# A change to a kernel

A Trainium2 kernel in Tile. Each change is traced through the code before it is run; then its result is given, and at the end why.

## The inputs

From the reference program:

~~~python
D_MODEL = 1024
BATCH = 1
SEQ = 512
DEPTH = 1
HG_WIDTH = D_MODEL // 2
HG_HEAD_DIM = 128
HG_HEADS = HG_WIDTH // HG_HEAD_DIM
ML_WIDTH = D_MODEL - HG_WIDTH
ML_V_DIM = 128
ML_HEADS = ML_WIDTH // ML_V_DIM
ML_QK_DIM = ML_V_DIM // 2
D_MIX = HG_WIDTH + ML_WIDTH
CONV_WIDTH = 4
D_FF = 2816
CHUNK = 64
EPS = 1e-6
SPLIT_SIZES = (HG_WIDTH, HG_WIDTH, HG_WIDTH, HG_WIDTH,
               ML_HEADS * ML_QK_DIM, ML_HEADS * ML_QK_DIM,
               ML_WIDTH, ML_WIDTH,
               ML_HEADS, ML_HEADS)
D_IN = 4 * HG_WIDTH + 2 * ML_HEADS * ML_QK_DIM + 2 * ML_WIDTH + 2 * ML_HEADS
kernel_name = "hymba_hgrn2_mlstm_macaron_sandwich"
_drawn_inputs = setup_inputs
def setup_inputs(seed: int = 0) -> dict:
    key = jax.random.key(seed)
    ks = jax.random.split(key, 16)
    nrm = jax.random.normal
    gate_bias = jnp.concatenate([
        0.1 * nrm(ks[8], (DEPTH, ML_HEADS)),
        jnp.linspace(3.0, 6.0, ML_HEADS)[None, :] + 0.1 * nrm(ks[9], (DEPTH, ML_HEADS))], axis=-1)
    return {
        "x": nrm(ks[0], (BATCH, SEQ, D_MODEL), jnp.float32),
        "norm_pre": 1.0 + 0.05 * nrm(ks[1], (DEPTH, 3, D_MODEL)),
        "norm_post": 1.0 + 0.05 * nrm(ks[2], (DEPTH, 3, D_MODEL)),
        "ffn1_w_in": nrm(ks[3], (DEPTH, D_MODEL, 2 * D_FF)) * D_MODEL ** -0.5,
        "ffn1_w_out": nrm(ks[4], (DEPTH, D_FF, D_MODEL)) * D_FF ** -0.5,
        "w_mix_in": nrm(ks[5], (DEPTH, D_MODEL, D_IN)) * D_MODEL ** -0.5,
        "conv_w": nrm(ks[6], (DEPTH, CONV_WIDTH, 2 * ML_HEADS * ML_QK_DIM)) * CONV_WIDTH ** -0.5,
        "conv_b": 0.02 * nrm(ks[7], (DEPTH, 2 * ML_HEADS * ML_QK_DIM)),
        "mlstm_gate_bias": gate_bias,
        "hgrn_lb_logits": 0.5 * nrm(ks[10], (DEPTH + 1, HG_WIDTH)),
        "hgrn_norm": 1.0 + 0.05 * nrm(ks[11], (DEPTH, HG_WIDTH)),
        "mlstm_norm": 1.0 + 0.05 * nrm(ks[12], (DEPTH, ML_WIDTH)),
        "w_mix_out": nrm(ks[13], (DEPTH, D_MIX, D_MODEL)) * D_MIX ** -0.5,
        "ffn2_w_in": nrm(ks[14], (DEPTH, D_MODEL, 2 * D_FF)) * D_MODEL ** -0.5,
        "ffn2_w_out": nrm(ks[15], (DEPTH, D_FF, D_MODEL)) * D_FF ** -0.5,
    }
def setup_inputs(seed=0):
    import zlib
    import numpy as np
    out = dict(_drawn_inputs(seed))
    spreads = {}
    factors = {'conv_b': 4.876}
    for name, (base, spread) in spreads.items():
        noise = np.random.default_rng([zlib.crc32(name.encode()), seed]).standard_normal(out[name].shape)
        drawn = base * np.exp(spread * noise) if base else spread * noise
        out[name] = __import__('jax').numpy.asarray(drawn.astype(out[name].dtype))
    for name, factor in factors.items():
        out[name] = (out[name] * factor).astype(out[name].dtype)
    return out
~~~

## The kernel

This version passes the check below. Parts that the changes do not touch are left out, as marked.

~~~python
from collections import deque
from contextlib import ExitStack, contextmanager
import concourse.bass as bass
import concourse.tile as tile
from concourse import mybir
from concourse.masks import make_identity
F32 = mybir.dt.float32
F32R = mybir.dt.float32r
AF = mybir.ActivationFunctionType
ALU = mybir.AluOpType
PSUM = bass.MemoryType.PSUM
P = 128
T = 512
D = 1024
FF = 2816
NT = T // P
ND = D // P
NF = FF // P
EPS = 1e-6
RAW, WBUF, PAD, LATE, NEXT, FRONT, STEP = 3, 4, 128, 112, 64, 96, 16
PAIRS = NF // 2
HALF = T // 2
KH = ND // 2
QUARTER = 256
FILL = (6, 5, 2, 2)
NH = 4
W = 512
# ... lines 28 to 33 left out
HEADS = [("c1", 0), ("c3", 0), ("c2", 0), ("c4", 0), ("p1", 1), ("e1", 0), ("e3", 0)]
HEADS += [("e2", 0), ("p1", 2), ("p2", 1), ("e4", 0), ("p2", 2)]
ORDER = HEADS + [("p5", 1), ("p5", 2), ("p6", 1), ("p6", 2), ("p3", 1), ("p7", 1), ("p3", 2), ("p4", 1), ("p7", 2)]
for _t in range(HEAD, PAIRS):
    if _t == FILLED:
        ORDER += [("p1", _t), ("p5", _t), ("p4", _t - 1), ("p2", _t), ("p6", _t), ("p1", _t + 1), ("p3", _t), ("p7", _t)]
    else:
        ORDER += [("p1", _t)] * (_t != FILLED + 1) + [("p5", _t), ("p4", _t - 1)] + [(p, _t) for p in ("p6", "p2", "p3", "p7")]
# ... lines 42 to 48 left out
SUMS = {0: (("p1", 0), ("p2", 0)), 1: (("p1", 1), ("p6", 0))}
for _r in range(2, PAIRS):
    _s, _t, _n = SEQ[_r - 1], SEQ[_r], [t for t in SEQ[_r + 1 : _r + 2] if t not in ONCE]
    SUMS[_t] = (("p3", _s) if _t in ONCE else ("p1", _t)), ("p4", _s)
# ... lines 53 to 55 left out
    else:
        ORDER2 += [("p6", _t)] + ([("p1", t) for t in _n] if _t in ONCE else [("p2", _t)])
    ORDER2 += [("p3", _t)] + [("p1", t) for t in _n if _t not in ONCE] + [("p7", _t)]
# ... lines 59 to 66 left out
LAST, APART, TWICE = {"f1": 4, "f2": 2}, (5, 7, 9), (5, 9)
# ... lines 68 to 72 left out
LIES = {"any": (0, -16, -80, 48), "mix": (-16, 0, -80, 48), "out": (-80, 48, 0, -16)}
class Load:
    def __init__(self, key, src, a, b, ring="raw", depth=3, ahead=3, group=None):
        self.key, self.src, self.a, self.b, self.ring, self.depth, self.ahead = key, src, a, b, ring, depth, ahead
        self.group = group
class Item:
    def __init__(self, key, loads, rows=None, adds=(), dst=None, sums=False):
        self.key, self.loads, self.rows, self.adds, self.dst, self.sums = key, loads, rows, adds, dst, sums
        self.reads = {key, *(k for pair in adds for k in pair)}
class Layer:
    def __init__(self, ctx, tc, aps):
        self.tc, self.nc = tc, tc.nc
        self.__dict__.update(aps)
        nc = self.nc
        pool = lambda name, **kw: ctx.enter_context(tc.tile_pool(name=name, bufs=1, **kw))
        self.cp, self.wp, self.sp, self.psp = pool("cp"), pool("wp"), pool("sp"), pool("psp", space=PSUM)
        self.uid, self.hold = 0, ()
        self.wt, self.free, self.slot = None, deque(), {}
        self.ident = self.cp.tile([P, P], F32, name="ident")
        make_identity(nc, self.ident)
# ... lines 93 to 100 stand in the diff
        self.prm = self.cp.tile([P, 36], F32, name="prm")
        self.dram = dram = ctx.enter_context(tc.tile_pool(name="sums", bufs=1, space=bass.MemoryType.DRAM))
        self.sums_of = {
            (f, h, k2): dram.tile([P, 4, QUARTER], F32, name=f"{f}sums{h}_{k2}")
            for f in ("f1", "f2") for h in range(2) for k2 in OUT[f][h] if k2 in QUARTERED[f][h]
        }
    def nm(self, s):
        self.uid += 1
        return f"{s}_{self.uid}"
    def ps(self):
        return self.psp.tile([P, 512], F32, tag="ps", bufs=8, name=self.nm("ps"))
    def col(self, n=1):
        return self.sp.tile([P, n], F32, tag=f"col{n}", bufs={1: 12}.get(n, 4), name=self.nm("col"))
    def gain(self, tag, row):
        g = self.cp.tile([P, D], F32, tag=tag, bufs=1, name=self.nm(tag))
        self.nc.sync.dma_start(g, row.broadcast_to([P, D]))
# ... lines 117 to 122 left out
        self.row = self.hf[:, 14:16, :].rearrange("p a t -> p (a t)")
# ... lines 124 to 126 left out
    def gain_row(self, row, h):
        v = slice(512 * h, 512 * h + 512)
# ... lines 129 to 135 left out
    def spin(self, n, x):
        for _ in range(n):
            self.nc.tensor.matmul(self.spare[:, :P], x, x, start=True, stop=True)
    def mm3(self, ps, sh, sl, mh, ml, start, stop, **kw):
        mm = self.nc.tensor.matmul
        mm(ps, sh, mh, start=start, stop=False, **kw)
        mm(ps, sh, ml, start=False, stop=False, **kw)
        mm(ps, sl, mh, start=False, stop=stop, **kw)
    def xop(self, k, part, t0, t1):
        q = self.xq[2 * (t0 // HALF) + k // KH]
        return q[:, part, k % KH, t0 % HALF : (t1 - 1) % HALF + 1]
    def weights(self, items):
# ... lines 148 to 150 left out
        for n, it in enumerate(self.items):
# ... lines 152 to 159 left out
        for ld in order:
            ring = rings.setdefault(ld.ring, [])
            before = ring[-ld.depth] if len(ring) >= ld.depth else None
            at = -1 if before is None else users[before.key][-1]
            ats[ld] = max(at, users[ld.key][0] - ld.ahead, ats[ring[-1]] if ring else -1)
            ring.append(ld)
            if ld.group is not None:
                latest[ld.group] = max(latest.get(ld.group, -1), at)
# ... lines 168 to 171 left out
    def load_due(self, n):
        lds = self.due.pop(n, ())
        for ld in lds:
            pool = self.wp if ld.ring == "raw" else self.hpool
# ... lines 176 to 186 left out
    def load(self, ld):
        self.loaded = self.nc.sync.dma_start(self.raw[ld.key], ld.src)
        if ld.key[:2] == ("f1", "out"):
            self.loaded1 = self.loaded
    def lie(self, kind):
        used = [o for _, o, _ in self.slot.values()]
        at = LIES[kind]
        first = 1 + (kind == "out")
        tries = [(n, d) for n in self.free for d in (at[:first] if n < 2 else at[first - 1 :: -1])]
        for n, d in tries + [(n, d) for d in at[first:] for n in self.free]:
            o = FRONT + 2 * D * n + d
            if o + 2 * D <= self.wt.shape[1] and all(abs(o - a) >= 2 * D for a in used):
                return n, o
    def split(self):
# ... lines 201 to 203 left out
        _, a, b = raw.shape
        if it.dst:
            w = it.dst()
        else:
            if self.wt is None:
                self.wt = self.wp.tile([P, 2 * D * WBUF + FRONT + PAD], F32R, name="w")
# ... lines 210 to 213 left out
            w = self.wt[:, o : o + 2 * D].rearrange("p (b k t) -> p b k t", b=2, k=a)
            self.slot[id(w)] = n, o, w
        hi, lo = self.both(w)
        if it.sums:
            raw, hi, lo = (self.flat(v)[:, QUARTER:] for v in (raw, hi, lo))
        self.ready.append((w, it.dst is not None))
        rows = it.rows
        if rows is None:
            nc.scalar.copy(hi, raw)
            yield
            self.low = nc.vector.tensor_tensor(lo, raw, hi.bitcast(F32), op=ALU.subtract)
        else:
            for j in range(a):
                nc.scalar.activation(hi[:, j], raw[:, j], AF.Copy, scale=rows[:, j : j + 1])
            yield
            for j in range(a):
                nc.vector.scalar_tensor_tensor(
                    lo[:, j], raw[:, j], rows[:, j : j + 1], hi[:, j].bitcast(F32), op0=ALU.mult, op1=ALU.subtract
                )
        with self.behind(*self.hold):
            for out, other in it.adds:
                o, c = self.raw[out], self.raw[other]
                late = out[1] >= (HEAD if out[0] == "f1" else 1)
                added = (nc.vector if late else nc.gpsimd).tensor_tensor(o, o, c, op=ALU.add)
# ... lines 238 to 241 left out
        yield
# ... lines 243 to 249 left out
    def place(self, t, o):
        return t[:, o : o + 2 * D].rearrange("p (b k t) -> p b k t", b=2, k=KH)
    def feed(self, most=WBUF):
        while self.items and self.alive + sum(not own for _, own in self.ready) < most:
            for _ in self.split():
# ... lines 255 to 264 left out
            self.free.append(self.slot.pop(id(w))[0])
    def rpow(self, ss, a, b):
        nc = self.nc
        n = ss.shape[1]
        m, r = self.col(n), self.col(n)
        nc.gpsimd.tensor_scalar(m, ss, a, b, op0=ALU.mult, op1=ALU.add)
        nc.gpsimd.tensor_tensor(r, m, self.nhalf[:, :n], op=ALU.pow)
        return r
    def turn(self, src, h):
        pt = self.ps()
        for c in range(4):
# ... lines 276 to 288 stand in the diff
        dst = self.xh[h][:, :, :, v]
        yield
        self.nc.scalar.copy(dst[:, 0], pv)
        yield
# ... lines 293 to 298 stand in the diff
        v = slice((i % 2) * P, (i % 2 + 1) * P)
        f = [x[:, :, v] for x in self.xf]
        sub = lambda out, a, b: nc.vector.tensor_tensor(out, a, b, op=ALU.subtract)
        hi = lambda dst, src: nc.scalar.copy(dst[0][:, :, v], src)
        lo = lambda dst, src: sub(dst[1][:, :, v], src, dst[0][:, :, v].bitcast(F32))
        p1, p0 = self.turn(src, 1), self.turn(src, 0)
        a22 = self.hf[:, 10 + i, :].rearrange("p (c t) -> p c t", c=KH)
        s1, s2, s3, s4 = self.left["e1"], self.sq[0], self.sq[2], self.sq[1]
        a21, two = self.left["e1"], self.left["e2"]
        if not self.second:
            hi(a21, p0)
        hi(two, p1)
        nc.scalar.copy(a22, p1)
        if not self.second:
            lo(a21, p0)
        self.lowed = lo(two, p1)
        yield
        sub(p1, p0, a22)
        sub(p0, p0, f[0])
        hi(s3, p0)
        lo(s3, p0)
        yield
        sub(p0, f[0], p1)
        hi(s1, p1)
        lo(s1, p1)
        yield
        hi(s2, p0)
        sub(p1, f[1], p0)
        lo(s2, p0)
        yield
        hi(s4, p1)
        lo(s4, p1)
# ... lines 331 to 340 stand in the diff
            next(self.gs[-1])
    def junk(self):
        return self.sp.tile([P, 512], F32, tag="junk", bufs=1, name=self.nm("junk"))
    def rms(self, parts, scale=1.0, n=2):
        nc = self.nc
        s2 = 1.0 / (scale * scale)
        b = s2 * EPS
        for h in range(n):
            ss, m = self.col(), self.col()
            out = self.junk()[:, : parts[h].shape[1]]
            self.square = nc.scalar.activation(out, parts[h], AF.Square, accum_out=ss)
            nc.gpsimd.tensor_scalar(m, ss, s2 / D, b, op0=ALU.mult, op1=ALU.add)
            b = m
            yield
        r = self.col()
        self.pow = nc.gpsimd.tensor_tensor(r, b, self.nhalf[:, :1], op=ALU.pow)
        yield r
    def pre(self, i, g, turned=False):
        r, xn = self.root(i, turned)
# ... lines 360 to 362 left out
    def root(self, i, turned=False):
        x = self.xs[:, i, :]
        parts = [x[:, :512], x[:, 512:]]
        *_, r = self.rms(parts[::-1] if turned else parts)
        if i % 2:
            xn = self.hf[:, 16:18, :].rearrange("p a t -> p (a t)")
        else:
            xn = self.sp.tile([P, D], F32, tag="xn", bufs=1, name=self.nm("xn"))
        return r, xn
    def scaled(self, i, g, r, xn, h):
        v = slice(512 * h, 512 * h + 512)
        scaled = self.nc.vector.scalar_tensor_tensor(xn[:, v], self.xs[:, i, v], r, g[:, v], op0=ALU.mult, op1=ALU.mult)
        self.normed = [self.square, scaled]
    def post0(self, pieces, g, scale):
        y, parts = self.st("y"), []
        rms = self.rms(parts, scale, 2 * len(pieces))
        for ps, v in pieces:
            parts.append(ps)
            next(rms)
            self.nc.vector.tensor_tensor(y[:, v], ps, g[:, v], op=ALU.mult)
        return y, parts, rms
    def post1(self, i, y, parts, rms, pieces, g, out=None):
        nc = self.nc
        for ps, v in pieces:
            parts.append(ps)
            next(rms)
            o = ps if out is None else out[:, v]
            nc.vector.tensor_tensor(o, ps, g[:, 512 + v.start : 512 + v.stop], op=ALU.mult)
        r = next(rms)
        late = (1, pieces[0][0] if out is None else out)
        turned, added = out is None and i == NT - 1, None
        for h, v in (late, (0, y)) if turned else ((0, y), late):
            x = self.xs[:, i, 512 * h : 512 * h + 512]
            with self.behind(*[added] * (turned and added is not None)):
                added = nc.vector.scalar_tensor_tensor(x, v, r, x, op0=ALU.mult, op1=ALU.add)
        self.added = [self.square, added]
    @contextmanager
    def behind(self, *instructions):
        with ExitStack() as stack:
            for i in instructions:
                stack.enter_context(self.tc.issue_after(i.ins))
            yield
    def last(self, mm, ys, pieces, g, after, trans, head, out=lambda i: ()):
# ... lines 406 to 414 left out
    def in_mm(self, ps, w, t0, t1):
        hs = [(t, t + HALF) for t in range(t0, t1, HALF)]
        for k in range(ND):
            self.in_k(ps, w, k, hs)
    def in_k(self, ps, w, k, hs):
        mm = self.nc.tensor.matmul
        for n, (a, b) in enumerate(((0, 0), (0, 1), (1, 0))):
            for m, (u0, u1) in enumerate(hs):
                mm(
                    ps[:, u0:u1], w[:, a, k, :], self.xop(k, b, u0, u1),
                    start=k + n + m == 0, stop=k == ND - 1 and n == 2, skip_group_check=True,
                )
    def head_pass(self, t, m):
        if t == len(self.head):
            self.head.append((self.pull(), self.ps()))
        (w, ps), (a, b) = self.head[t], ((0, 0), (0, 1), (1, 0))[m]
        for k in range(ND):
            self.nc.tensor.matmul(
                ps[:, :HALF], w[:, a, k, :], self.xop(k, b, 0, HALF), start=m + k == 0, stop=m == 2 and k == ND - 1
            )
    def head4(self, trans, scaled):
        self.head = []
        lows = [self.low]
        self.full_split()
        with self.behind(*lows, self.low):
            scaled(2, 0)
        with self.behind(self.added[0]):
            self.full_split()
            with self.behind(self.low):
# ... lines 444 to 453 left out
    def open_ffn(self, ctx, second=False):
# ... lines 455 to 458 left out
        self.xf = [self.hf[:, j : j + 2, :].rearrange("p a (b t) -> p (a b) t", t=HALF) for j in (NF - 4, NF - 2)]
        sq = [hp.tile([P, 2 * D + PAD], F32R, tag="s", bufs=3, name=self.nm("sq")) for _ in range(3)]
        self.sq = [self.both(self.place(t, LATE)) for t in sq]
        xq = [self.both(x) for x in self.xh]
        self.stay = [self.place(t, NEXT) for t in sq]
        self.left = {"p1": xq[0], "p2": xq[1], "p4": xq[3], "p5": xq[2], "p6": self.sq[0], "p7": self.sq[2], "p3": self.sq[1]}
        self.left.update({"c1": xq[0], "c2": xq[1], "c3": xq[0], "c4": xq[1]})
        self.left.update({"e1": xq[2], "e2": xq[3], "e3": xq[2], "e4": xq[3]})
        self.gs, self.held, self.copies = [], {}, []
        self.hs, self.bank, self.later, self.u, self.had = deque(), {}, deque(), {}, set()
    def prod(self, p, t, feed=True):
# ... lines 470 to 472 left out
        into = {"p2": "p1", "p4": "p5", "c2": "c1", "c4": "c3", "e2": "e1", "e4": "e3"}.get(p, p)
        if p == "p3" and t >= self.filled:
            into = "p6"
        ps = self.bank[into, t] = self.bank.get((into, t)) or self.ps()
# ... lines 477 to 494 left out
        had, bank, nc = self.had, self.bank, self.nc
# ... lines 496 to 545 left out
        for _ in range(4):
# ... lines 547 to 551 left out
        for _ in range(2):
# ... lines 553 to 680 left out
        for _ in self.split():
# ... lines 682 to 717 left out
        self.nc.vector.tensor_tensor(lo, src, hi.bitcast(F32), op=ALU.subtract)
    def h_tile(self, k2, dst=None):
        hi, lo = dst or self.s_place()
        src = self.hf[:, 2 * k2 : 2 * k2 + 2, :]
        self.two_parts(hi, lo, src)
        return hi, lo
    def h_quarters(self, k2, n=None):
        src = self.by_chunk(k2)
        once = lambda pool, tag, bufs, o: pool.tile([P, D], F32R, tag=tag, bufs=bufs, name=self.nm("once"))[:, o:]
        if n is not None:
            parts = self.x_place(n)
        else:
            places = [(self.wp, "raw", RAW, P - 2 * STEP), (self.cp, "gpre", 1, STEP // 2)]
            parts = [once(*places[k2 in APART and m]) for m in range(2)]
        parts = [v[:, : 3 * QUARTER].rearrange("p (k c t) -> p k c t", c=2, t=P) for v in parts]
# ... lines 733 to 748 left out
    def s_tile(self, f):
        parts = self.s_place()
        self.two_parts(*parts, f)
        parts = [t.rearrange("p k (c u t) -> p k u c t", u=2, t=P) for t in parts]
# ... lines 753 to 778 left out
    def ffn_out(self, gpost_row, scale, after, trans, head):
# ... lines 780 to 783 left out
        low = self.low
# ... lines 785 to 806 left out
        def plain(C, w, h, i, v, begin):
            hi, lo = ([t[:, kk * 512 : (kk + 1) * 512] if len(t.shape) == 2 else t[:, kk] for kk in range(2)] for t in h)
# ... lines 809 to 823 left out
        def quartered(C, M, a, s, begin, early):
# ... lines 825 to 831 left out
            v, at = self.pull(), (1, 0, 2, 3)
# ... lines 833 to 840 left out
        def common(M, t):
            p1, q, x, y = t
# ... lines 843 to 859 left out
        for half in range(2):
            C = [[self.ps() for _ in range(2)] for _ in range(2)]
            M, T, left = None, None, len(QF[half])
            for m, k2 in enumerate(OF[half][: PAIRS - LF * half]):
                more(n + 2)
                h, sums = made.popleft()
                if sums:
                    begin = M is None
                    if begin:
                        M = {p: self.ps() for p in ("p1", "p5", "p7", "p6")}
                    quartered(C, M, h, sums, begin, half and OF[1][m : m + 2] == list(TWICE)[::-1])
                    left -= 1
                    if left == 0:
                        T = common(M, [self.hf[:, j, :] for j in ROWS] if half else [self.st("c") for _ in range(4)])
# ... lines 874 to 916 left out
        for _ in range(n):
# ... lines 918 to 927 left out
        w, ps = self.pull(), self.ps()
# ... lines 929 to 938 left out
    def t_mm(self, ps, w, k, kk, i, turned=None):
        s = (i * P, (i + 1) * P)
        xh, xl = (turned[i // 2, k // KH][:, b, k % KH, :] if turned and i % 2 else self.xop(k, b, *s) for b in range(2))
# ... lines 942 to 964 left out
    def mix_items(self):
        w, wo = self.w_mix_in[0], self.w_mix_out[0]
        made = []
        def item(src, a, b, rows=None):
# ... lines 969 to 973 left out
        pair = lambda m, k2, c0: m[k2 * 2 * P : (k2 + 1) * 2 * P, c0 : c0 + 512].rearrange("(k p) d -> p k d", p=P)
# ... lines 975 to 982 left out
    def ffn_items(self, name, w_in, w_out):
# ... lines 984 to 999 left out
        def load(t, r, group=None, once=None):
# ... lines 1001 to 1004 left out
            src = w_in[k * 4 * P : (k + 1) * 4 * P, c0 : c0 + 2 * P].rearrange("(k p) f -> p k f", p=P)
            key = (name, t, r) if once is None else (name, t, r, once)
            return Load(key, src, KH, 2 * P, *ring, 8, group)
        if second:
# ... lines 1009 to 1012 left out
            for n, (p, t) in enumerate(ORDER2):
                key = (name, t, place[p]) + ((once.index((p, t)),) if (p, t) in once else ())
                dst = (lambda n=2 * (n == 0): self.stay[n]) if n < 2 else None
                made.append(Item(key, own.get((p, t), ()), None, adds.get((p, t), ()), dst))
        else:
            own = {("p1", t): [load(t, r) for r in "abdc"] for t in range(2, PAIRS)}
            own["c1", 0] = [load(t, r, None if (t, r) == (0, "d") else name) for t in range(2) for r in "acbd"]
            stay = {"c1": 2, "c3": 0, "c4": 1}
            for p, t in ORDER:
                if p[0] == "e":
                    continue
                dst = (lambda n=stay[p]: self.stay[n]) if p in stay else None
                made.append(Item((name, t, place[p]), own.get((p, t), ()), None, adds.get((p, t), ()), dst))
        for h in range(2):
            for k2 in OUT[name][h]:
                src = w_out[k2 * 2 * P : (k2 + 1) * 2 * P, h * 512 : (h + 1) * 512].rearrange("(k p) d -> p k d", p=P)
                key = (name, "out", h, k2)
                four = k2 in QUARTERED[name][h]
                made.append(Item(key, [Load(key, src, 2, 512, "raw2", 5, 8)], sums=four))
                if four:
                    key, src = (*key, "sums"), self.sums_of[name, h, k2].rearrange("p (a j) f -> p a (j f)", a=2)
                    made.append(Item(key, [Load(key, src, 2, 512, "raw2", 5, 8)]))
# ... lines 1035 to 1037 left out
    def lower_bound(self):
        nc, mc = self.nc, self.cp
# ... lines 1040 to 1043 left out
        nc.vector.tensor_tensor(e0, l0, mx, op=ALU.subtract)
        nc.vector.tensor_tensor(e1, l1, mx, op=ALU.subtract)
# ... lines 1046 to 1053 left out
    def small_params(self):
        nc = self.nc
        mc = self.cp
# ... lines 1057 to 1071 left out
        self.one = mc.tile([P, 1], F32, name="one")
# ... lines 1073 to 1075 left out
    def masks(self, mc, mb):
# ... lines 1077 to 1079 left out
        for n, c in enumerate(LEVELS):
# ... lines 1081 to 1094 left out
    def forget_gates(self, mb):
# ... lines 1096 to 1108 left out
        for p, f in enumerate(fs):
# ... lines 1110 to 1119 left out
        for p, f in enumerate(fs):
            G = mb.tile([P, 2, T], F32, tag="G", bufs=2, name=self.nm("G"))
            for a in range(2):
                for c in range(NT):
                    s = slice(c * P, (c + 1) * P)
# ... lines 1125 to 1129 left out
    def hgrn_decays(self, p):
# ... lines 1131 to 1133 left out
        nc.vector.tensor_tensor(H, G, H, op=ALU.subtract)
# ... lines 1135 to 1140 left out
            G.rearrange("p a (c t) -> p a c t", c=NT)[:, :, 1:, :], AF.Exp,
        )
        d = self.sp.tile([P, 2, T], F32, tag="xn", bufs=1, name=self.nm("ek"))
        parity = lambda t: t.rearrange("p (n o) s -> p n o s", o=2)
        for odd, out in enumerate((parity(chunks(d))[:, :, 0], parity(chunks(d))[:, :, 1, ::-1])):
            e, h = (parity(t)[:, :, odd] for t in (end, chunks(H)))
            nc.vector.tensor_tensor(out, e.broadcast_to([P, 4, P]), h, op=ALU.subtract)
        nc.scalar.activation(d, d, AF.Exp)
        return d
    def hgrn_edges(self, p, d):
# ... lines 1151 to 1161 stand in the diff
        q, kk, G = self.q[p], self.kk[p], self.G[p]
        blk = lambda t: t.rearrange("p a t -> p (a t)").rearrange("p (b two c) -> p b two c", two=2, c=c)
        qe = self.st("qe")
        qe3 = qe.rearrange("p (b c) -> p b c", c=c)
        if c > 1:
            ref = blk(G)[:, :, 0, c - 1 : c].broadcast_to([P, 512 // c, c])
            nc.vector.tensor_tensor(qe3, blk(G)[:, :, 1, :], ref, op=ALU.subtract)
            el = self.st("el").rearrange("p (m s) -> p m s", s=P)
            for odd in range(2):
                halves = lambda t: t.rearrange("p m (b two c) -> p m b two c", two=2, c=c)[:, :, :, 0, :]
                chunk = lambda t: halves(t.rearrange("p a (c o s) -> p (a c) o s", o=2, s=P)[:, :, odd, :])
                g = chunk(G)
                nc.vector.tensor_tensor(
                    halves(el[:, :, ::-1] if odd else el), g[:, :, :, c - 1 : c].broadcast_to(g.shape), chunk(kk), op=ALU.subtract
# ... lines 1176 to 1180 left out
        yield
# ... lines 1182 to 1184 left out
        yield
# ... lines 1186 to 1188 left out
        else:
            for m in range(NT):
                v = slice(m * P, (m + 1) * P)
                nc.tensor.matmul(sc[:, v], ke[:, m, :], qe[:, v], start=True, stop=True)
        yield
        two = lambda t: t.rearrange("p m (x c) -> p m x c", c=c)
        so = self.sT[:, 8 * p : 8 * p + 8, :].rearrange("p (m o) t -> p m (o t)", o=2)
        so = so.rearrange("p m (x two c) -> p m x two c", two=2, c=c)[:, :, :, 1, :]
        mk = self.mask[:, n].rearrange("p o t -> p (o t)")[:, None, :].broadcast_to([P, NT, P])
        nc.vector.copy_predicated(so, two(mk), two(sc.rearrange("p (m t) -> p m t", m=NT)))
        yield
    def hgrn_levels(self, p, kes, per, then=lambda: None):
        L = [self.hgrn_level(p, n, kes[n % 2]) for n in range(len(LEVELS))]
        N = len(L)
        next(L[0])
        next(L[0])
        self.hgrn_diag(p)
        self.fill(per // 2)
        next(L[0])
        d = self.hgrn_decays(p)
        self.fill(per // 2)
        next(L[1])
        next(L[0])
        self.fill(per)
        for n in range(1, N, 2):
            if n > 1:
                next(L[n])
            next(L[n])
            next(L[n + 1])
            if n > 1:
                next(L[n - 2])
                next(L[n - 1])
            next(L[n + 1])
            self.fill(2 * per)
            next(L[n])
            next(L[n + 1])
# ... lines 1225 to 1227 left out
        next(L[N - 2])
        next(L[N - 1])
    def hgrn_diag(self, p):
        nc = self.nc
        kr = self.st("kr").rearrange("p (a n s) -> p a n s", a=2, n=2)
        nc.scalar.copy(kr, self.kk[p].rearrange("p a (n o s) -> p a n o s", o=2, s=P)[:, :, :, 1, ::-1])
        for a in range(2):
            sc = self.ps()
            for c in range(NT):
                s = slice(c * P, (c + 1) * P)
# ... lines 1238 to 1240 left out
            two = lambda t: t.rearrange("p (n o s) -> p n (o s)", o=2, s=P)
            nc.vector.copy_predicated(
                two(self.sT[:, 4 * h : 4 * h + 4, :].rearrange("p n s -> p (n s)")),
                self.eye.rearrange("p o s -> p (o s)")[:, None, :].broadcast_to([P, 2, 2 * P]), two(sc),
            )
    def hgrn_states(self):
        nc = self.nc
        banks = [self.ps() for _ in range(NT - 1)]
        for c, ps in enumerate(banks):
            for h in range(NH):
                nc.tensor.matmul(
                    ps[:, h * P : (h + 1) * P], self.kdt[:, h, c * P : (c + 1) * P], self.vh[:, c, h, :], start=True, stop=True
                )
        for c, ps in enumerate(banks):
# ... lines 1255 to 1263 left out
    def gate_weights(self, mc, mb):
        nc = self.nc
        raw = mb.tile([P, ND, 8], F32, name="graw")
        nc.sync.dma_start(raw, self.w_mix_in[0][:, MG : MG + 8].rearrange("(k p) f -> p k f", p=P))
        self.gw = mb.tile([P, ND, 100], F32R, name="gw")
        nc.gpsimd.memset(self.gw.bitcast(I32), 0)
        for g in range(2):
            hi, lo = (self.gw[:, :, c0 + 32 * g : c0 + 32 * g + 4] for c0 in (0, 64))
            r = raw[:, :, 4 * g : 4 * g + 4]
            nc.gpsimd.tensor_copy(hi, r)
            nc.gpsimd.tensor_tensor(lo, r, hi.bitcast(F32), op=ALU.subtract)
    def job_rows(self):
        ps = self.ps()[:100]
        self.make_sums()
        for k in range(ND):
            for n in range(2):
                for m in range(2):
                    v = slice(HALF * m, HALF * (m + 1))
                    self.nc.tensor.matmul(
                        ps[:, v], self.gw[:, k, :], self.xop(k, n, HALF * m, HALF * (m + 1)),
                        start=k + n + m == 0, stop=k == ND - 1 and n == 1, skip_group_check=True,
                    )
            if k % 2 == 1 and k < ND - 1:
                yield
        self.z = self.mb.tile([36, 2, T], F32, tag="tmp", bufs=1, name="z")
        self.nc.scalar.copy(self.z[:, 1], ps[64:100])
        self.nc.vector.scalar_tensor_tensor(self.z[:, 0], ps[0:36], self.gb, self.z[:, 1], op0=ALU.add, op1=ALU.add)
        self.got.add("rows")
        yield
    def gate_rows(self, mc):
# ... lines 1294 to 1302 left out
        nc.vector.scalar_tensor_tensor(lf, x, 0.0, lf, op0=ALU.min, op1=ALU.subtract)
        nc.vector.tensor_tensor_scan(B, self.one[32:36].broadcast_to([4, T]), lf, 0.0, op0=ALU.mult, op1=ALU.add)
        nc.vector.tensor_copy(b, B)
        nc.vector.tensor_tensor(i, i, b, op=ALU.subtract)
# ... lines 1307 to 1317 left out
        def by_tokens():
            self.aT = mc.tile([P, NT, NH], F32, name="aT")
            self.emT = mc.tile([P, NT, NH], F32, name="emT")
            for out, rows in ((self.aT, first), (self.emT, least)):
                for c in range(NT):
                    nc.sync.dma_start(out[:, c, :], rows[:, c * P : (c + 1) * P].rearrange("h p -> p h"))
        return by_tokens
    def spread_maxima(self):
        self.m = []
        for n, tag in enumerate(("gpre", "gpost")):
            m = self.cp.tile([P, 2, T], F32, tag=tag, bufs=1, name=self.nm("m"))
            self.nc.sync.dma_start(m, self.maxima[None, 2 * n : 2 * n + 2, :].broadcast_to([P, 2, T]))
            self.m += [m[:, a].rearrange("p (c t) -> p c t", c=NT) for a in range(2)]
    def conv(self, n, ps):
        nc = self.nc
        x = self.st("cx")
        nc.scalar.copy(x, ps)
        self.turned_x(n // 2, n % 2)
        tap = lambda j: self.prm[:, 4 * j + n : 4 * j + n + 1]
        y = self.qk[:, n, :]
# ... lines 1338 to 1341 left out
    def mlstm_head(self, h):
# ... lines 1343 to 1346 left out
        nc.vector.tensor_tensor(e4, self.aT[:, :, h : h + 1].broadcast_to([P, NT, P]), m, op=ALU.subtract)
        end = self.mend[:, h, :].rearrange("p (c o) -> p c o", o=1)
        nc.vector.tensor_copy(end, m[:, :, P - 1 : P])
        r = slice(64 * (h % 2), 64 * (h % 2) + 64)
        d = self.qdm[r, h // 2].rearrange("p (c t) -> p c t", c=3)
        nc.vector.tensor_tensor(d, end[r, :3].broadcast_to([64, 3, P]), m[r, 1:], op=ALU.subtract)
# ... lines 1353 to 1357 left out
        yield
        o = 64 * (h % 2)
        sc = self.ps()
        for c in range(NT):
            s = slice(c * P, (c + 1) * P)
            nc.tensor.matmul(sc[:, s], self.qk[o : o + 64, 2 + h // 2, s], self.qk[o : o + 64, h // 2, s], start=True, stop=True)
            yield
        nc.vector.scalar_tensor_tensor(self.pT[:, h, :], sc, 0.125, e, op0=ALU.mult, op1=ALU.mult)
        yield
    def mlstm_scores(self, mc):
# ... lines 1368 to 1373 left out
        next(H[0])
        next(H[1])
        for h in range(0, NH, 2):
            self.fill(3)
            for g in H[h + 2 : h + 4]:
                next(g)
            self.fill(3)
            for _ in range(NT + 1):
                next(H[h])
                next(H[h + 1])
        nc.vector.tensor_tensor(w, self.aT, self.mend.rearrange("p h c -> p c h"), op=ALU.subtract)
        nc.scalar.activation(w, w, AF.Exp)
        self.kw = mc.tile([P, 2, 3, P], F32, name="kw")
        self.C = mc.tile([P, 2, 3, 258], F32, name="C")
        nc.gpsimd.memset(self.C, 0.0)
        dcs = self.sp.tile([P, 8], F32, tag="col2", bufs=4, name="dcs")[:, :4].rearrange("p (q c) -> p q c", q=2)
        for a in range(2):
            r = slice(64 * a, 64 * a + 64)
            n = self.mend[r].rearrange("p (q a) c -> p q a c", a=2)[:, :, a, :]
# ... lines 1393 to 1408 stand in the diff
            d = self.qdm[:, p, :]
            nc.vector.scalar_tensor_tensor(d, self.qk[:, p, P:], 0.125, d, op0=ALU.mult, op1=ALU.mult)
            self.fill(3)
        banks = {}
        for c in range(3):
            for p in range(2):
                if c < 2:
                    for at in ((0, p), (1, p)) if c == 0 else ((2, p),):
                        ps = banks[at] = self.ps()
                        for a in range(2):
                            r = slice(64 * a, 64 * a + 64)
                            nc.tensor.matmul(
                                ps[r, :129], self.kw[:, p, at[0], r], self.vm[:, at[0], 2 * p + a, :], start=True, stop=True
                            )
            for p in range(2):
                ps = banks[c, p]
                for a in range(2):
                    r = slice(64 * a, 64 * a + 64)
                    v = slice(129 * a, 129 * a + 129)
# ... lines 1428 to 1434 left out
    def hgrn_values(self, c):
# ... lines 1436 to 1444 left out
        yield
# ... lines 1446 to 1448 left out
        yield
        y = self.y[:, c, :W]
        for h in range(NH):
            v = slice(h * P, (h + 1) * P)
            nc.vector.scalar_tensor_tensor(y[:, v], ph[:, v], f[:, h : h + 1], y[:, v], op0=ALU.mult, op1=ALU.mult)
        yield
    def mlstm_values(self, c):
        nc = self.nc
        s = slice(c * P, (c + 1) * P)
# ... lines 1458 to 1470 left out
        yield
# ... lines 1472 to 1481 left out
        yield
        for p in range(2):
            nc.vector.tensor_tensor(
                self.y[:, c, W + 256 * p : W + 256 * p + 256].rearrange("p (a v) -> p a v", a=2),
# ... lines 1486 to 1489 left out
        yield
    def chunks(self, make, n):
        G = [make(c) for c in range(NT)]
        for s in range(NT + 2):
            for back in (2, 1, 0):
                if 0 <= s - back < NT:
                    next(G[s - back])
            self.fill(n)
    def mixer(self):
# ... lines 1499 to 1501 left out
        with tc.tile_pool(name="ma", bufs=1) as ma:
            self.vh = ma.tile([P, NT, NH, P], F32, name="vh")
            self.qk = ma.tile([P, NT, T], F32, name="qk")
            self.sT = ma.tile([P, 16, P], F32, name="sT")
            self.qd = ma.tile([P, NH, 3 * P], F32, name="qd")
            self.kdt = ma.tile([P, NH, 3 * P], F32, name="kdt")
            self.S = self.kdt.rearrange("p h (c v) -> p h c v", v=P)
            self.eend = ma.tile([P, 16], F32, name="eend")
            with tc.tile_pool(name="mb", bufs=1) as mb:
# ... lines 1511 to 1513 left out
                self.xr1 = ma.tile([P, 2, D], F32R, tag="vm", bufs=1, name="xr1")
# ... lines 1515 to 1521 left out
                self.jobs.append(self.job_t("hi", lambda i, ps: nc.scalar.copy(self.vh[:, i].rearrange("p h v -> p (h v)"), ps), self.xr))
# ... lines 1523 to 1533 left out
                self.until("rows")
                nc.scalar.activation(self.qk, self.qk, AF.Silu)
                self.hgrn_levels(1, kes, FILL[1], self.gate_rows(ma))
            with tc.tile_pool(name="mc", bufs=1) as mc:
                self.y = mc.tile([P, NT, D], F32, name="y")
                self.jobs.append(self.job_t("hg", lambda i, ps: nc.scalar.activation(self.y[:, i, :W], ps, AF.Silu)))
                self.until("hi")
                self.spread_maxima()
                self.hgrn_states()
                self.mlstm_scores(mc)
                self.jobs.append(self.job_t("mo", self.gate_mo))
                self.chunks(self.mlstm_values, FILL[2])
# ... lines 1546 to 1553 stand in the diff
            self.vm = ma.tile([P, NT, NH, 129], F32, tag="vm", bufs=1, name="vm")
            self.nc.gpsimd.memset(self.vm[:, :, :, P : P + 1], 1.0)
        self.nc.scalar.copy(self.vm[:, i, :, :P], ps.rearrange("p (h v) -> p h v", h=NH))
    def gate_mo(self, i, ps):
        nc = self.nc
        g = self.st("mo")
        nc.scalar.activation(g, ps, AF.Sigmoid)
        y = self.y[:, i, W:]
        nc.vector.tensor_tensor(y, y, g, op=ALU.mult)
    def mix_out0(self):
        self.g = self.gain("gpost", self.norm_post[0][1:2, :])
        acc = [self.ps() for _ in range(NT)]
        self.ys = []
# ... lines 1567 to 1574 stand in the diff
                if part:
                    self.ys.append(self.post0([(acc[i], slice(0, 512))], self.g, 1.0))
            for w in ws:
                self.drop(w)
    def mix_out1(self, *then):
        acc = [self.ps() for _ in range(NT)]
        ws = [self.pull() for _ in range(4)]
        def mm4(i):
            for k2, w in enumerate(ws):
                for kk in range(2):
                    self.t_mm(acc[i], w, 2 * k2 + kk, kk, i)
                if i == NT - 1:
                    self.drop(w)
                yield 3 - k2
        self.last(mm4, self.ys, lambda i: [(acc[i], slice(0, 512))], self.g, *then)
def layer(tc, aps):
    with ExitStack() as ctx:
# ... lines 1592 to 1600 left out
        def norm(i, row=None):
# ... lines 1602 to 1612 left out
        def trans(i):
            L.to_t(i, xn[i])
        def trans_s(i):
            L.to_s(i, xn[i])
        def store(i):
            for h in range(2):
                v = slice(512 * h, 512 * h + 512)
                nc.sync.dma_start(out[0, i * P : (i + 1) * P, v], L.xs[:, i, v])
        with ExitStack() as f1:
            L.open_ffn(f1)
            with tc.manual_schedule():
                first = L.start_loads()
                L.warm()
                for i in range(NT):
                    for h in range(2):
                        v = slice(512 * h, 512 * h + 512)
# ... lines 1629 to 1637 left out
                gp[0] = L.cp.tile([P, D], F32, tag="gpre", bufs=1, name=L.nm("gpre"))
# ... lines 1639 to 1653 left out
def kernel(**inputs):
# ... lines 1655 to 1665 left out
    for i, (shape, dtype) in enumerate(_OUTS):
# ... lines 1667 to 1672 left out
~~~

## The check

Each version is built for the chip and then run in the instruction-level simulator with its race detector on. The run must end, and the outputs must be finite and agree with the reference within bounds. A version can fail by a data race, a semaphore race, a deadlock, NaN or inf, wrong values, a read of memory that it has not written, or a refusal by the build. The simulator fills memory that was never written with NaN and refuses most reads of bytes that still belong to an earlier tile. Tile gives a tile its slot at its first write; tiles of one tag take their slots in the order in which the code first writes them, while other ready work may be reordered; a deadlock over slots is found when the kernel is built.

## Change 1, to the kernel above

~~~diff
--- before.py
+++ after.py
@@ -93,8 +93,8 @@
         self.nhalf = self.cp.tile([P, 8], F32, name="nhalf")
         nc.gpsimd.memset(self.nhalf, -0.5)
         self.xs = self.cp.tile([P, NT, D], F32, name="xs")
-        xq = {n: self.cp.tile([P, 2 * D + 2 * STEP * (n == 0)], F32R, name=f"xq{n}") for n in (1, 2, 3, 0)}
-        self.xt = [xq[n] for n in range(4)]
+        xq = self.cp.tile([P, 8 * D + 2 * STEP], F32R, name="xq")
+        self.xt = [xq[:, 2 * D * o : 2 * D * (o + 1) + 2 * STEP * (o == 3)] for o in (3, 0, 1, 2)]
         self.xq = [t[:, : 2 * D].rearrange("p (b k t) -> p b k t", b=2, k=KH) for t in self.xt]
         x0 = self.xt[0].rearrange("p (b x) -> p b x", b=2)[:, :, :D].rearrange("p b (k t) -> p b k t", k=KH)
         self.xh = [x0, *self.xq[1:]]
@@ -276,13 +276,32 @@
             k = 4 * h + c
             self.nc.tensor.transpose(pt[:, c * P : (c + 1) * P], src[:, k * P : (k + 1) * P], self.ident)
         return pt.rearrange("p (c t) -> p c t", c=4)
-    def two(self, dst, i, src):
-        v = slice((i % 2) * P, (i % 2 + 1) * P)
-        self.nc.scalar.copy(dst[:, 0, :, v], src)
-        self.low = self.nc.vector.tensor_tensor(dst[:, 1, :, v], src, dst[:, 0, :, v].bitcast(F32), op=ALU.subtract)
-    def to_t(self, i, src, halves=(0, 1)):
-        for h in halves:
-            self.two(self.xq[2 * (i // 2) + h], i, self.turn(src, h))
+    def turns(self, srcs):
+        pts = [self.ps() for _ in range(2)]
+        for n, src in enumerate(srcs):
+            for u, pt in enumerate(pts):
+                r = slice(64 * u, 64 * u + 64)
+                self.nc.tensor.transpose(pt[:, 64 * n : 64 * n + 64], src[r], self.ident[r, r])
+        return [pt[:, : 64 * len(srcs)] for pt in pts]
+    def tiles(self, src, n=4):
+        return [src[:, k * P : (k + 1) * P] for k in range(n)]
+    def pair(self, a, b):
+        return bass.AP(a.tensor, a.offset, [a.ap[0], [b.offset - a.offset, 2], *a.ap[1:]])
+    def parts(self, hi, lo, src):
+        self.nc.scalar.copy(hi, src)
+        self.low = self.nc.vector.tensor_tensor(lo, src, hi.bitcast(F32), op=ALU.subtract)
+    def at(self, i, u):
+        return slice((i % 2) * P + 64 * u, (i % 2) * P + 64 * u + 64)
+    def to_t(self, i, src):
+        x = self.xq[2 * (i // 2) : 2 * (i // 2) + 2]
+        for u, pt in enumerate(self.turns(self.tiles(src, ND))):
+            hi, lo = (self.pair(*(t[:, b, :, self.at(i, u)] for t in x)) for b in range(2))
+            self.parts(hi, lo, pt.rearrange("p (h k t) -> p h k t", h=2, t=64))
+    def to_t2(self, i, h, srcs):
+        x = self.xq[2 * (i // 2) + h]
+        for u, pt in enumerate(self.turns([t for src in srcs for t in self.tiles(src)])):
+            hi, lo = (self.pair(*(x[:, b, :, self.at(c, u)] for c in range(2))) for b in range(2))
+            self.parts(hi, lo, pt.rearrange("p (c k t) -> p c k t", c=2, t=64))
     def part(self, i, h, src):
         pv = self.turn(src, h)
         v = slice(i * P, (i + 1) * P)
@@ -293,6 +312,15 @@
         self.nc.vector.tensor_tensor(dst[:, 1], pv, dst[:, 0].bitcast(F32), op=ALU.subtract)
         yield
         self.nc.scalar.copy(self.xf[h][:, :, v], pv)
+        yield
+    def part2(self, i, u, pt):
+        pv = pt.rearrange("p (h k t) -> p h k t", h=2, t=64)
+        v = self.at(i, u)
+        hi, lo = (self.pair(*(self.xh[h][:, b, :, v] for h in range(2))) for b in range(2))
+        self.nc.scalar.copy(hi, pv)
+        self.nc.vector.tensor_tensor(lo, pv, hi.bitcast(F32), op=ALU.subtract)
+        yield
+        self.nc.scalar.copy(self.pair(*(x[:, :, v] for x in self.xf)), pv)
         yield
     def sums(self, i, src):
         nc = self.nc
@@ -331,10 +359,9 @@
         yield
     def to_s(self, i, src):
         if i < 2:
-            for h in range(2):
-                g = self.part(i, h, src)
-                for _ in range(3):
-                    next(g)
+            for u, pt in enumerate(self.turns(self.tiles(src, ND))):
+                g = self.part2(i, u, pt)
+                next(g)
                 self.copies.append(g)
         else:
             self.gs.append(self.sums(i, src))
@@ -1151,11 +1178,9 @@
         nc = self.nc
         qd = self.qd[:, 2 * p : 2 * p + 2, :]
         nc.vector.tensor_tensor(qd, self.q[p][:, :, P:], qd, op=ALU.mult)
-        for a in range(2):
-            pt = self.ps()
-            for c in range(NT - 1):
-                nc.tensor.transpose(pt[:, c * P : (c + 1) * P], d[:, a, c * P : (c + 1) * P], self.ident)
-            nc.scalar.copy(self.kdt[:, 2 * p + a, :], pt[:, : 3 * P])
+        for u, pt in enumerate(self.turns([t for a in range(2) for t in self.tiles(d[:, a], NT - 1)])):
+            kd = self.kdt[:, 2 * p : 2 * p + 2, :].rearrange("p a (c k) -> p a c k", c=3)[:, :, :, 64 * u : 64 * u + 64]
+            nc.scalar.copy(kd, pt.rearrange("p (a c k) -> p a c k", a=2, c=3))
     def hgrn_level(self, p, n, ke):
         nc = self.nc
         c = LEVELS[n]
@@ -1393,16 +1418,15 @@
             nc.vector.tensor_tensor(dcs[r], n[:, :, 0:2], n[:, :, 1:3], op=ALU.subtract)
         nc.scalar.activation(dcs, dcs, AF.Exp)
         nc.scalar.activation(self.qdm, self.qdm, AF.Exp)
-        turned = [self.ps() for _ in range(2)]
-        for p, pt in enumerate(turned):
-            for c in range(3):
-                nc.tensor.transpose(pt[:, c * P : (c + 1) * P], self.qk[:, 2 + p, c * P : (c + 1) * P], self.ident)
-        for p in range(2):
+        for a, pt in enumerate(self.turns([t for p in range(2) for t in self.tiles(self.qk[:, 2 + p], 3)])):
             wp = self.col(8)[:, :6]
-            nc.vector.tensor_copy(wp.rearrange("p (c a) -> p c a", a=2), w[:, :3, 2 * p : 2 * p + 2])
+            p = a
+            nc.vector.tensor_copy(
+                wp.rearrange("p (n c) -> p n c", c=3), w[:, :3].rearrange("p c (n a) -> p n c a", a=2)[:, :, :, a]
+            )
             nc.vector.tensor_tensor(
-                self.kw[:, p].rearrange("p c (a d) -> p (c a) d", a=2),
-                turned[p][:, : 3 * P].rearrange("p (n d) -> p n d", d=64),
+                self.kw.rearrange("p n c d -> p (n c) d")[:, :, 64 * a : 64 * a + 64],
+                pt.rearrange("p (n d) -> p n d", d=64),
                 wp[:, :, None].broadcast_to([P, 6, 64]),
                 op=ALU.mult,
             )
@@ -1546,8 +1570,8 @@
                 self.until("hg")
                 self.chunks(self.hgrn_values, FILL[3])
                 self.until("mo")
-                for i in range(NT):
-                    self.to_t(i, self.y[:, i], (0,))
+                for i in (0, 2):
+                    self.to_t2(i, 0, [self.y[:, i + n, :W] for n in range(2)])
                 self.mix_out0()
     def values_mv(self, ma, i, ps):
         if i == 0:
@@ -1567,8 +1591,8 @@
         for part in range(2):
             ws = [self.pull() for _ in range(2)]
             for i in range(NT):
-                if part:
-                    self.to_t(i, self.y[:, i], (1,))
+                if part and i % 2 == 0:
+                    self.to_t2(i, 1, [self.y[:, i + n, W:] for n in range(2)])
                 for n, w in enumerate(ws):
                     for kk in range(2):
                         self.t_mm(acc[i], w, 2 * (2 * part + n) + kk, kk, i)
~~~

### Trace

1. The hunks, in order.
- `__init__`: four tiles `xq1, xq2, xq3, xq0` become one F32R tile `xq` of `8 * D + 2 * STEP` columns; `self.xt` are views.
- `two` and the old `to_t` go; new `turns` (two "ps" slots, 64-row transposes), `tiles`, `pair` (hand-built `bass.AP`), `parts`, `at`, `to_t`, `to_t2`.
- New generator `part2`: writes `xh[0..1]` and `xf[0..1]` through `pair`.
- `to_s`, i < 2: `turns` plus `part2` replace `part`.
- `hgrn_edges`: `kdt` is written in 64-column halves.
- `mlstm_scores`: `kw` is written per 64-column half; `wp` re-indexed.
- `mixer`: `to_t2(i, 0, ...)` for i = 0, 2.
- `mix_out0`: `to_t2(i, 1, ...)` at even i of part 1.

2. Do the views of `xq` overlap? Width is 8192 + 32 = 8224, the same total as 3 × 2048 + 2080. `xt[0]` (o = 3) is 6144:8224, `xt[1]` 0:2048, `xt[2]` 2048:4096, `xt[3]` 4096:6144: disjoint. `x0` splits 2080 into two parts of 1040, so its high part starts at 6144 and its low part at 7184, ending at 8208. One tile in place of four can only add ordering, and every dependency follows program order, so no cycle arises from the merge.

3. Are the transposes in `turns` legal? For u = 1, `src[r]` is partitions 64:128 by 128 columns, `self.ident[r, r]` a 64 × 64 identity starting at partition 64, and the output `pt[:, 64 * n : 64 * n + 64]` is 128 partitions by 64 fp32. The Trainium skill, in "TensorE: Matmul & The Clock Gate", states that the row position of a tile follows where both operands start in SBUF, at 0, 32, 64 or 96; both start at 64 here. With `ND` = 8 sources, n = 7 writes 448:512, the end of the bank; with six sources the last is 320:384, and the returned view is cut to 384, so only written columns are read.

4. Do the two row tiles collide? u = 0 and u = 1 alternate on TensorE and are different row tiles. The Trainium skill, in "PSUM — Partial Sum Buffer", states that different row tiles must not access one bank at the same time and that software has to keep them apart. Within one call `pts = [self.ps() for _ in range(2)]` gives each u its own live tile, hence its own bank, and all eight writes into one bank come from one row tile. When a slot that `turns` used is reused, its previous tile was read by ScalarE or VectorE first, and the release waits on those readers, which wait on the earlier writes. The same page says several transposes packed in one bank are sound since nothing accumulates.

5. Do the `pair` steps land on the right bytes? Dim 0 stays `a.ap[0]`; the inserted dim is an element step inside a partition.
- `to_t`, i = 0, 1: a in `xq[0]` at 6144, b in `xq[1]` at 0: step −6144. For i = 2, 3: 2048 to 4096, step +2048.
- `part2`: high 6144 to 0, step −6144; low 7184 to 1024, step −6160.
- `xf`: rows 18:20 and 20:22 of `hf` (NF = 22); `self.hf[:, 16:18, :]` serves as a D-wide `xn`, so a row is 512 and the step is 1024.
- `to_t2`: `at(0, u)` to `at(1, u)`, step 128.
All are shorter than one row of the tensor and fit the 16-bit step field named in the Trainium skill's "SBUF — State Buffer" (32768 fails), which also reports a backward step as measured on VectorE. Both views always lie in one tensor, which is what hunk 1 provides. Each pattern has three free dims (2, 4, 64). No printed line shows the builder refusing a negative step.

6. Does `to_t` match the old layout? Source n = 4h + k, so `"p (h k t)"` with t = 64 maps bank u to tokens 64u:64u+64 of chunk i. For i = 3, u = 1, `at` gives 192:256 in `xq[2]` and `xq[3]`; for i = 0, u = 0, 0:64. Over u the old slice `(i % 2) * P` onward is covered in full. `self.low` is still set, now by `parts`. Any caller of `two` or of `to_t` with `halves` in the lines left out cannot be seen; the two printed ones are replaced.

7. `part2` against `part`. The first `next(g)` issues high then low, as three steps of `part` did; the second issues the `xf` copy and yields. Two generators per i are appended to `self.copies`, as before, and each holds one "ps" slot until that copy, so pressure on the eight slots at that point is unchanged. One difference: each generator now fills half the tokens of both `xf[0]` and `xf[1]`. The consumer of `self.copies` is left out. `sums` reads both `f[0]` and `f[1]` at `v`, which needs both generators of chunk i − 2 drained, the same need as before.

8. `hgrn_edges`. Sources are ordered a, then c: n = 3a + c, matching `"p (a c k)"`. Bank u holds source partitions 64u:64u+64, formerly columns c·128 + 64u onward, and `kd` selects exactly `64 * u : 64 * u + 64` of each 128 block. `kdt` is complete after both copies, before `hgrn_states` reads it.

9. `mlstm_scores`. Old weight for `kw[:, p, c, 64a:]` was `w[:, c, 2p + a]`. New: `"p c (n a) -> p n c a"` at index a gives `wp[n, c] = w[c, 2n + a]`, and `kw` viewed as (n c) meets bank a, whose block 3n + c is head 2n + a of chunk c. These agree. `p = a` feeds only `qdm[:, p, :]` and `qk[:, p, P:]`, run once for 0 and 1. Both slots are taken before the loop, as `turned` was, so `self.fill(3)` sees the same count.

10. `to_t2` in `mixer`: i = 0 writes `xq[0]`, i = 2 writes `xq[2]`, from `y[:, i + n, :W]`, finished by the `hgrn_values` chunks. Block 4c + k matches `"p (c k t)"`.

11. `mix_out0`, part 1. At i = 0 `xq[1]` gets tokens 0:256 before `t_mm` reads k = 4..7 for i = 0 and 1; at i = 2 `xq[3]` likewise. `y[:, :, W:]` is final after `until("mo")`. Slots: four `acc` plus two turn tiles is six of eight. At i = 2, `acc[0]` and `acc[1]` have their last readers in `post0` of earlier trips, and the turn tiles of i = 0 are freed by earlier instructions, so nothing waits on later work.

12. Weighing. No certain fault was found. Possible ones, in order: a refusal of the hand-built negative-step pattern or the 64-row transpose, then a tracking slip on those patterns showing as a race. The riskiest new access is the pair of row-tile transposes, closed by `pts = [self.ps() for _ in range(2)]`; the next is the −6160 step, closed by the single `xq` tile. The forecast is a pass.

Verdict before the run: it passes the check (chance of passing: 77 in 100).

### Result

The version passed the check. It also gave the right result on a Trainium2 chip.

## Why change 1 passed

A near version failed with a data race:

~~~text
PsumBankConflict: PSUM bank conflict (core 0): PE WRITE(ps_45_332) and the earlier PE WRITE(ps_45_332) both use PSUM bank 6, partitions 0-31, and nothing orders them: the earlier instruction is PE instruction #102 and engine PE is only synchronized with PE instructions through #28. PSUM collision: two Tensor Engine matmuls from different row tiles (stationary operands at SBUF partitions 64 and 0, tiling mode 64x128) write the same PSUM bank quadrant (partitions 0-127 and 0-127) without ordering. The PE array runs different row tiles of one tiling mode concurrently; on trn2 this is NRT error 1004 (PSUM_COLLISION) at 4 or more fp32 columns per matmul and silently wrong sums at 1-2 columns.
[cut]
~~~

From that version to this one (the hunks that bear on the fault; 6 others are left out):

~~~diff
--- before.py
+++ after.py
@@ -277,30 +277,32 @@
             self.nc.tensor.transpose(pt[:, c * P : (c + 1) * P], src[:, k * P : (k + 1) * P], self.ident)
         return pt.rearrange("p (c t) -> p c t", c=4)
-    def turns(self, *srcs):
-        pts = [self.ps() for _ in srcs]
-        for c in range(len(srcs[0])):
-            for swap in range(2):
-                for r in range(2):
-                    n, rows = r ^ swap, slice(64 * r, 64 * r + 64)
-                    self.nc.tensor.transpose(
-                        pts[n][:, c * P + 64 * r : c * P + 64 * r + 64], srcs[n][c][rows], self.ident[rows, rows]
-                    )
-        return pts
+    def turns(self, srcs):
+        pts = [self.ps() for _ in range(2)]
+        for n, src in enumerate(srcs):
+            for u, pt in enumerate(pts):
+                r = slice(64 * u, 64 * u + 64)
+                self.nc.tensor.transpose(pt[:, 64 * n : 64 * n + 64], src[r], self.ident[r, r])
+        return [pt[:, : 64 * len(srcs)] for pt in pts]
     def tiles(self, src, n=4):
         return [src[:, k * P : (k + 1) * P] for k in range(n)]
-    def turned(self, *srcs):
-        return [pt.rearrange("p (c t) -> p c t", c=4) for pt in self.turns(*(self.tiles(src) for src in srcs))]
-    def two(self, dst, i, src):
-        v = slice((i % 2) * P, (i % 2 + 1) * P)
-        self.nc.scalar.copy(dst[:, 0, :, v], src)
-        self.low = self.nc.vector.tensor_tensor(dst[:, 1, :, v], src, dst[:, 0, :, v].bitcast(F32), op=ALU.subtract)
+    def pair(self, a, b):
+        return bass.AP(a.tensor, a.offset, [a.ap[0], [b.offset - a.offset, 2], *a.ap[1:]])
+    def parts(self, hi, lo, src):
+        self.nc.scalar.copy(hi, src)
+        self.low = self.nc.vector.tensor_tensor(lo, src, hi.bitcast(F32), op=ALU.subtract)
+    def at(self, i, u):
+        return slice((i % 2) * P + 64 * u, (i % 2) * P + 64 * u + 64)
     def to_t(self, i, src):
-        for h, pv in enumerate(self.turned(src[:, :512], src[:, 512:])):
-            self.two(self.xq[2 * (i // 2) + h], i, pv)
+        x = self.xq[2 * (i // 2) : 2 * (i // 2) + 2]
+        for u, pt in enumerate(self.turns(self.tiles(src, ND))):
+            hi, lo = (self.pair(*(t[:, b, :, self.at(i, u)] for t in x)) for b in range(2))
+            self.parts(hi, lo, pt.rearrange("p (h k t) -> p h k t", h=2, t=64))
     def to_t2(self, i, h, srcs):
-        for n, pv in enumerate(self.turned(*srcs)):
-            self.two(self.xq[2 * (i // 2) + h], i + n, pv)
-    def part(self, i, h, src, pv=None):
-        pv = pv or self.turn(src, h)
+        x = self.xq[2 * (i // 2) + h]
+        for u, pt in enumerate(self.turns([t for src in srcs for t in self.tiles(src)])):
+            hi, lo = (self.pair(*(x[:, b, :, self.at(c, u)] for c in range(2))) for b in range(2))
+            self.parts(hi, lo, pt.rearrange("p (c k t) -> p c k t", c=2, t=64))
+    def part(self, i, h, src):
+        pv = self.turn(src, h)
         v = slice(i * P, (i + 1) * P)
         dst = self.xh[h][:, :, :, v]
~~~

The weak place is the pair of 64-row transposes in `turns`. Operands at SBUF partitions 0 and 64 are different row tiles. The rule comes from the Trainium skill, "PSUM — Partial Sum Buffer": different row tiles must not access one PSUM bank at the same time, and software has to keep them apart. The message states the same rule.

The near version took `pts = [self.ps() for _ in srcs]`, one bank per source, and chose the bank with `n, rows = r ^ swap, slice(64 * r, 64 * r + 64)`. At swap = 0, rows 0:64 go to `pts[0]` and rows 64:128 to `pts[1]`. At swap = 1 they cross, so each bank is written from both row tiles back to back. The message shows this: two PE writes to `ps_45_332` in bank 6, "stationary operands at SBUF partitions 64 and 0", nothing ordering them. Which call of `turns` it was is not named.

The passing version ties the bank to the row tile: `pts = [self.ps() for _ in range(2)]` with `r = slice(64 * u, 64 * u + 64)`, so `pts[u]` only receives row tile u. The full 128-row transposes of the starting kernel never had two row tiles.

The trace in hindsight. Step 4 decided it: one live "ps" tile per u keeps each bank to one row tile. 

Steps 5 to 7 rested on things not printed. Step 5 inferred the 512-wide row of `hf` and left open a refusal of the negative steps (−6144, −6160). Step 6 could not see other callers of `two` or `to_t`, and step 7 could not see the consumer of `self.copies`. The clean build, the simulator pass and the right result on the chip settle all three for this version.

To carry over. When a change splits TensorE transposes or matmuls into row tiles by slicing the operands at partitions 0 and 64, list for each PSUM tile which row tiles write it. Row tiles of one tiling mode must not share a PSUM bank quadrant, unless a wait or an explicit drain separates the writes.
